# A change to a kernel

A Trainium2 kernel in raw Bass. Each change is traced through the code before it is run; then its result is given, and at the end why.

## The inputs

From the reference program:

~~~python
D_MODEL = 1024
BATCH = 1
SEQ = 256
DEPTH = 2
N_META = 16
N_HEADS = 16
N_KV_HEADS = 4
HEAD_DIM = 64
GROUP = N_HEADS // N_KV_HEADS
WINDOW = 128
BLOCK = 128
ATTN_SCALE = 1.0 / math.sqrt(HEAD_DIM)
Q_DIM = N_HEADS * HEAD_DIM
KV_DIM = N_KV_HEADS * HEAD_DIM
QKV_DIM = Q_DIM + 2 * KV_DIM
NEG_INF = -1e30
NUM_BUCKETS = 32
MAX_EXACT = NUM_BUCKETS // 2
MAX_DISTANCE = 128
RWKV_HEAD = 64
RWKV_HEADS = D_MODEL // RWKV_HEAD
D_DECAY_LORA = 64
D_AAA_LORA = 64
D_GATE_LORA = 160
GN_EPS = 64e-5
D_FF = int(round(8 * D_MODEL / 3 / 256)) * 256
N_EXPERTS = 8
TOP_K = 2
D_FF_EXPERT = 7 * D_MODEL // 2
ALPHA = (2 * DEPTH) ** 0.25
BETA = (8 * DEPTH) ** -0.25
LN_EPS = 1e-5
N_ATTN = (DEPTH + 1) // 2
N_RWKV = DEPTH // 2
kernel_name = "hybrid_swa_sink_rwkv7_moe_deepnorm"
~~~

The reference program's inputs, by name, type and shape:

~~~text
x: float32 [1, 256, 1024]
meta_tokens: float32 [16, 1024]
rel_bias: float32 [32, 16]
ln_mix_g: float32 [2, 1024]
ln_mix_b: float32 [2, 1024]
ln_ffn_g: float32 [2, 1024]
ln_ffn_b: float32 [2, 1024]
attn_w_qkv: float32 [1, 1024, 1536]
attn_b_qkv: float32 [1, 1536]
attn_sinks: float32 [1, 16]
attn_w_o: float32 [1, 1024, 1024]
rwkv_mu: float32 [1, 6, 1024]
rwkv_w0: float32 [1, 1024]
rwkv_w1: float32 [1, 1024, 64]
rwkv_w2: float32 [1, 64, 1024]
rwkv_a0: float32 [1, 1024]
rwkv_a1: float32 [1, 1024, 64]
rwkv_a2: float32 [1, 64, 1024]
rwkv_g1: float32 [1, 1024, 160]
rwkv_g2: float32 [1, 160, 1024]
rwkv_k_k: float32 [1, 1024]
rwkv_k_a: float32 [1, 1024]
rwkv_r_k: float32 [1, 16, 64]
rwkv_w_rkv: float32 [1, 3, 1024, 1024]
rwkv_lnx_g: float32 [1, 1024]
rwkv_lnx_b: float32 [1, 1024]
rwkv_w_o: float32 [1, 1024, 1024]
ffn_w_gu: float32 [1, 1024, 5632]
ffn_w_down: float32 [1, 2816, 1024]
moe_router: float32 [1, 1024, 8]
moe_w_gu: float32 [1, 8, 1024, 7168]
moe_w_down: float32 [1, 8, 3584, 1024]
~~~

## The kernel

This version passes the check below. Parts that the changes do not touch are left out, as marked.

~~~python
from contextlib import ExitStack
import numpy as np
import concourse.bass as bass
from concourse import mybir
from concourse.alu_op_type import AluOpType as ALU
F32, I32 = mybir.dt.float32, mybir.dt.int32
F32R = mybir.dt.float32r
ACT = mybir.ActivationFunctionType
AX = mybir.AxisListType
P = 128
D = 1024
KC = D // P
N_META, SEQ = 16, 256
T = N_META + SEQ
HEADS, KV_HEADS, HD = 16, 4, 64
WINDOW = 128
D_FF, D_FFE, EXPERTS = 2816, 3584, 8
FT, FTE = D_FF // P, D_FFE // P
ALPHA = 4 ** 0.25
LN_EPS, GN_EPS = 1e-5, 64e-5
# ... lines 21 to 34 left out
KN_ALL = 515
# ... lines 36 to 42 left out
CH = 64
N_CH = 1 + SEQ // CH
START = [0] + [N_META + CH * i for i in range(SEQ // CH)]
TEXT = slice(N_META, T)
# ... lines 47 to 101 left out
GROUP = 512
# ... lines 103 to 115 left out
CAP = 96
TOKENS = T - N_META
TT = TOKENS // P
PASSES = -(-TOKENS // CAP)
HALF = EXPERTS // 2 * CAP
JOBS = 2 * KC
# ... lines 122 to 124 left out
def gn_scaled(k):
    return GN_ROOT + (1 if k == 0 else 2 * k)
# ... lines 127 to 132 stand in the diff
NORM_BANK = [4, 4, 0, 4]
BIG_SLOTS_AT, BIG_PUT, BIG_SCATTER = 0, 1, 1
BLK = 32
BLOCKS = CAP // BLK
MASKS = ["low2", "low2T", "upper_eq", "upper"] + [f"off{b}" for b in LEVELS] + ["eye64"]
def build(nc, A, OUT):
    ctx = ExitStack()
    with ctx:
        def sb(name, shape, dtype=F32):
            return ctx.enter_context(nc.sbuf_tensor(name, shape, dtype))
        def sem(name):
            return ctx.enter_context(nc.semaphore(name))
        ring = sb("ring", [P, SLOTS, TILES * P])
        h = sb("h", [P, KC, T])
        with nc.sbuf_tensor("z", [P, KC, T], F32) as z, nc.sbuf_tensor("sq", [P, KC, T], F32) as sq:
            pass
        z_r, sq_r = sb("z_rounded", [P, KC, T], F32R), sb("sq_rounded", [P, KC, T], F32R)
        rstd = sb("rstd", [P, T])
        eye = sb("eye", [P, P])
        ones_d = sb("ones_d", [P, P])
# ... lines 153 to 157 left out
        with nc.sbuf_tensor("arena", [P, ARENA], F32) as arena, nc.sbuf_tensor("spare", [P, SPARE], F32) as spare:
# ... lines 159 to 164 left out
        PS = ctx.enter_context(nc.psum_tensor("PS", [P, 8, 512], F32))
        scratch = nc.dram_tensor("bias_lines", (HEADS, 2 * LINE), F32, kind="Internal").ap()
        def carve(start, *shape, memory=arena):
            n = int(np.prod(shape))
            assert start + n <= memory.shape[1], (start, shape)
            v = memory[:, start:start + n]
            if len(shape) == 1:
                return v
            names = "abcde"[:len(shape)]
            return v.rearrange(f"p ({' '.join(names)}) -> p {' '.join(names)}", **dict(zip(names, shape)))
# ... lines 175 to 192 left out
        bias = carve(4196, HEADS * KN_ALL)
# ... lines 194 to 262 left out
        put = sb("put", [P, EXPERTS, TOKENS], F32R)
# ... lines 264 to 276 left out
        before = next_of(EXPERTS, EXPERTS)
# ... lines 278 to 281 left out
        place = next_of(TT, EXPERTS)
        slot_gate = next_of(EXPERTS)
        most = next_of(1)
        places = next_of(PASSES * CAP + P)
        numbers = places[:, 0:PASSES * CAP]
        tri = places[:, PASSES * CAP:PASSES * CAP + P]
        BIG_AT = ARENA - IN_ARENA * BIG
        assert WORK_AT + taken[0] <= BIG_AT and IN_ROWS * BIG <= 2 * TT * D
# ... lines 290 to 292 left out
        BIG_FREE = [[n for n in range(SL_MOE - SLOTS, SL_MOE)
                     if BIG * i < TILES * P * (n % SLOTS + 1) and TILES * P * (n % SLOTS) < BIG * (i + 1)]
# ... lines 295 to 300 stand in the diff
        hi_free, slab_used = sem("rounded_weights_used"), sem("slab_multiplied")
        first_part, first_hi = [sem(f"first_slab_part{i}") for i in range(3)], sem("first_slab_quarters_rounded")
# ... lines 303 to 313 left out
        hn_ps, hn_hi_set, hn_split = sem("tokens_T_in_psum"), sem("tokens_T_rounded"), sem("tokens_T_split")
        x_ps, x_kept_a, x_kept_v = sem("gathered_in_psum"), sem("gathered_kept_by_scalar"), sem("gathered_kept_by_vector")
# ... lines 316 to 325 left out
        s_bias = [sem(f"bias{t}_loaded") for t in range(len(Q_TILES))]
# ... lines 327 to 334 left out
        zsum = [sem(f"residual{i}_added") for i in range(4)]
        z_front = [sem(f"residual{i}_six_tiles_summed") for i in range(3)]
        ln_pe = [sem(f"ln{i}_sums") for i in range(4)]
        ln_dve = [sem(f"ln{i}_vector_steps") for i in range(4)]
        ln_act = [sem(f"ln{i}_scalar_steps") for i in range(4)]
# ... lines 340 to 352 left out
        picked = sem("picks_built")
        yn_rounded, yn_split = sem("expert_out_rounded"), sem("expert_out_split")
# ... lines 355 to 362 stand in the diff
        block = ctx.enter_context(nc.Block())
        @block.sync
        def _(sp):
            sp.dma_start(rbias[0:33, :], A["rel_bias"]).then_inc(s_attn, 16)
            sp.dma_start(onehot[0:33, :], A["onehot"]).then_inc(s_attn, 16)
            sp.dma_start(h[:, 0:4, :], A["h0"][:, 0:4, :]).then_inc(s_h0, 16)
            sp.dma_start(h[:, 4:KC, :], A["h0"][:, 4:KC, :]).then_inc(s_h0_rest, 16)
            for i in range(4):
                sp.dma_start(quarter(ring[:, 0, :], i), quarter(A["slabs"][0, :, :], i))\
                  .then_inc(loaded[0] if i == 3 else first_part[i], 16)
            for j in range(1, SLOTS):
                if j == SL_WO:
                    for s in s_bias:
                        sp.wait_ge(s, 32)
                sp.dma_start(ring[:, j, :], A["slabs"][j, :, :]).then_inc(loaded[j], 16)
            def more_slabs(first, last, used):
                whole = -(-first // SLOTS), last // SLOTS
                for n in range(first, SLOTS * whole[0]):
                    sp.wait_ge(used, n - SLOTS + 1)
                    sp.dma_start(ring[:, n % SLOTS, :], A["slabs"][n, :, :]).then_inc(loaded[n % SLOTS], 16)
                with sp.Fori(*whole) as i:
                    for j in range(SLOTS):
                        sp.wait_ge(used, SLOTS * i + (j - SLOTS + 1))
# ... lines 386 to 388 left out
                for n in range(SLOTS * whole[1], last):
                    sp.wait_ge(used, n - SLOTS + 1)
                    sp.dma_start(ring[:, n % SLOTS, :], A["slabs"][n, :, :]).then_inc(loaded[n % SLOTS], 16)
# ... lines 392 to 395 left out
            for j in range(len(IN_RING)):
                sp.wait_ge(slab_taken, max(BIG_FREE[j]) + 1)
                load_big(j, j)
            sp.wait_ge(slab_used, SL_MOE)
            for j in range(len(IN_RING), BIG_SLOTS - IN_ROWS):
                load_big(j, j)
            sp.wait_ge(x_ps, JOBS)
            for j in range(BIG_SLOTS - IN_ROWS, BIG_SLOTS):
                load_big(j, j)
            with sp.Fori(1, N_BIG // BIG_SLOTS) as i:
                for j in range(BIG_SLOTS):
                    sp.wait_ge(big_used, BIG_SLOTS * i + (j - BIG_SLOTS + 1))
                    load_big(j, BIG_SLOTS * i + j)
            sp.wait_ge(rt_dve, RT_FLAG)
            with sp.If(sp.value_load(flag[0:1, 0:1]) > 0):
                with sp.Fori(0, PASSES - 1) as i:
                    for j in range(BIG_SLOTS):
                        sp.wait_ge(big_used, N_BIG * i + (N_BIG + j - BIG_SLOTS + 1))
                        if j == BIG_SLOTS - IN_ROWS:
                            sp.wait_ge(x_ps, JOBS * i + 2 * JOBS)
                        load_big(j, j)
                    with sp.Fori(1, N_BIG // BIG_SLOTS) as c:
# ... lines 418 to 427 stand in the diff
            pool.dma_start(sinks[:, :], A["sinks"].broadcast_to([P, HEADS])).then_inc(s_sinks, 16)
            pool.dma_start(vec[:, :], A["vecs"]).then_inc(s_early, 16)
            pool.dma_start(eye[:, :], A["squares"][:, 0:P]).then_inc(s_early, 16)
# ... lines 431 to 436 left out
            for t, (q0, qn, kn) in enumerate(Q_TILES):
                at = 1
                for s, k0, k1 in KEYS[t]:
                    src = bass.AP(tensor=scratch.tensor, offset=s * LINE + T - q0 - qn + k0,
                                  ap=[[1, qn], [2 * LINE, HEADS], [1, k1 - k0]])
                    pool.dma_start(bias_of(t)[0:qn, :, at:at + k1 - k0], src).then_inc(s_bias[t], 16)
                    at = at + k1 - k0
# ... lines 444 to 447 left out
            pool.dma_start(ones_d[:, :], A["squares"][:, P:2 * P]).then_inc(s_const, 16)
            pool.dma_start(same_head[:, :], A["squares"][:, 2 * P:3 * P]).then_inc(s_const, 16)
            pool.dma_start(mean_head[:, :], A["squares"][:, 3 * P:4 * P]).then_inc(s_const, 16)
            pool.dma_start(masks[:, :, :], A["masks"]).then_inc(s_const, 16)
            pool.dma_start(to_head[:, :, :], A["to_head"]).then_inc(s_const, 16)
            pool.dma_start(from_head[:, :, :], A["from_head"]).then_inc(s_const, 16)
# ... lines 454 to 467 left out
            def sum_front(l):
                cols = columns_of(l)
                pool.wait_ge(zsum[l], 2)
                pool.tensor_tensor(out=sq[:, KC - 1, cols], in0=z[:, 0, cols], in1=z[:, 1, cols], op=ALU.add)\
                    .then_inc(z_front[l], 1)
                for m in range(2, FRONT):
                    pool.wait_ge(zsum[l], m + 1)
# ... lines 475 to 479 left out
            pool.dma_start(lora1[:, :, :], A["lora1"]).then_inc(s_lora1, 16)
            pool.dma_start(w2a2, A["lora2"][:, 0, :]).then_inc(s_lora2, 16)
            pool.dma_start(g2[:, :, :], A["lora2"][:, 1:3, :]).then_inc(s_lora2, 16)
# ... lines 483 to 487 left out
            for part, c, *level in order:
# ... lines 489 to 492 left out
                if part == "first":
                    for g in range(2):
                        at = (slice(None), slice(4 * g, 4 * g + 4), slice(0, n))
# ... lines 496 to 498 left out
                    for g in range(2):
                        at = (slice(None), slice(4 * g, 4 * g + 4), slice(0, n))
# ... lines 501 to 503 left out
                elif part == "level":
                    for g in range(2):
                        at = (slice(None), slice(4 * g, 4 * g + 4), slice(0, n))
                        if len(levels_done) >= 2:
                            pool.wait_ge(c_pe, PT[("u", *levels_done[-2], g)])
                        pool.tensor_tensor(out=otm[len(levels_done) % 2][at], in0=ltm[q][at],
                                           in1=mask(f"off{LEVELS[level[0]]}"), op=ALU.mult).then_inc(c_pool, 1)
                    levels_done.append((c, level[0]))
                elif part == "x" and c:
                    at = (slice(None), slice(None), slice(START[c], START[c] + n))
                    pool.tensor_tensor(out=z[at], in0=r_[at], in1=k_[at], op=ALU.mult).then_inc(rk_steps, 1)
                    pool.wait_ge(rk_steps, c)
                    pool.tensor_tensor(out=z[at], in0=z[at], in1=v_all("r_k", n), op=ALU.mult).then_inc(rk_set, 1)
            for m in range(KC):
                pool.wait_ge(gn_dve, GN_NORMED + m)
                pool.tensor_tensor(out=gated_y[:, m, TEXT], in0=r_[:, m, TEXT], in1=g_[:, m, TEXT], op=ALU.mult)\
                    .then_inc(gn_pool, 1)
            sum_front(2)
            pool.wait_ge(slab_used, SL_MOE)
            pool.dma_start(router[:, :, :], A["router"]).then_inc(s_router, 16)
# ... lines 524 to 529 stand in the diff
                def mm(out, w, x, start, stop):
                    return pe.matmul(out, x, w, start=start, stop=stop) if tokens_stay else \
# ... lines 532 to 563 left out
            def layer_norm(l):
                cols = columns_of(l)
                n = (cols.stop - cols.start) // 4
                if l < 3:
                    pe.wait_ge(z_front[l], FRONT - 1)
                    mm = pe.matmul(PS[:, 0, cols], ones_d[:, :], sq[:, KC - 1, cols], start=True, stop=False)
                    if l == 0:
                        mm.then_inc(gu_free, 2)
                    for k in range(FRONT, KC):
                        pe.wait_ge(zsum[l], k + 1)
                        mm = pe.matmul(PS[:, 0, cols], ones_d[:, :], z[:, k, cols], start=False, stop=k == KC - 1)
                    mm.then_inc(ln_pe[l], 1)
                for k in range(KC):
                    pe.wait_ge(ln_act[l], k + 1)
                    for j in range(4):
                        mm = pe.matmul(PS[32 * j:32 * j + 32, 1, 0:n], ones_d[:, 0:32], by_group(sq[:, k, cols])[:, j, :],
                                       start=k == 0, stop=k == KC - 1)
                mm.then_inc(ln_pe[l], 1)
                if l < 3:
                    keep_clock(10, 7)
                pe.wait_ge(ln_dve[l], KC + 2)
                for j in range(4):
                    mm = pe.matmul(PS[:, NORM_BANK[l] + j, 0:n], ones_d[32 * j:32 * j + 1, :], rstd[32 * j:32 * j + 1, 0:n],
                                   start=True, stop=True)
                mm.then_inc(ln_pe[l], 1)
                if l == 1:
                    keep_clock(12, 3)
# ... lines 591 to 642 left out
            def transposes(u):
# ... lines 644 to 648 left out
                for p in range(2):
                    for i, (_, n) in enumerate(parts):
                        at = qn * (len(parts) * p + i)
# ... lines 652 to 752 left out
            for i, (name, m) in enumerate(ITEMS):
                at = slice(P * m, P * (m + 1))
# ... lines 755 to 828 left out
            def per_head(g, b, n_out, width, *pairs, col=0):
                for m in range(4 * g, 4 * g + 4):
                    at = col + CH * (m - 4 * g)
# ... lines 832 to 867 left out
            for part, c, *level in order:
                n, q = tokens_of(c), c % 2
                last = len(levels_of(c)) - 1
                if part == "first":
                    A, B, K, V = (rows_of(x, c) for x in (kk, a_, k_, v_))
# ... lines 873 to 958 left out
            for k in range(KC):
                pe.wait_ge(ln_act[2], LN_READY + k)
# ... lines 961 to 979 left out
            def gather(o):
                def rows_of(j, rows, first):
                    half, k = divmod(j, KC)
                    for t in range(TT):
                        mm = pe.matmul(PS[:, X_BANK[j % 8], 0:HALF], rows[:, t, P * k:P * k + P],
                                       pick[:, t, 4 * half:4 * half + 4, :].rearrange("p e c -> p (e c)"),
                                       start=first and t == 0, stop=not first and t == TT - 1)
                    return mm
                pe.wait_ge(hn_hi_set, TT * o + TT)
# ... lines 989 to 991 left out
                pe.wait_ge(hn_split, TT * o + TT)
                for j in range(2):
                    rows_of(j, hn_lo, False).then_inc(x_ps, 1)
# ... lines 995 to 1000 stand in the diff
                        pe.wait_ge(x_kept_v if j % 2 else x_kept_a, KC * o + (j // 2 - 3))
                    rows_of(j, hn_hi, True)
                    rows_of(j, hn_lo, False).then_inc(x_ps, 1)
            def gates_of_slots(o):
                pe.wait_ge(rt_dve, RT_GATES)
                for e in range(EXPERTS):
                    for t in range(TT):
                        mm = pe.matmul(PS[0:CAP, 4, 2 * EXPERTS * e:2 * EXPERTS * (e + 1)], pick[:, t, e, :],
                                       gates_hl[:, t, :, :].rearrange("p i e -> p (i e)"), start=t == 0, stop=t == TT - 1)
                mm.then_inc(slots_ps, 1)
            def slots_to_tokens(o):
                pe.wait_ge(slots_kept, o + 1)
                for e in range(EXPERTS):
                    for t in range(TT):
                        mm = pe.transpose(PS[0:CAP, 4 + e // 2, TOKENS * (e % 2) + P * t:TOKENS * (e % 2) + P * (t + 1)],
                                          pick[:, t, e, :].bitcast(F32), eye[:, :])
                mm.then_inc(put_ps, 1)
# ... lines 1018 to 1033 stand in the diff
                        for j, piece in w:
                            mm = pe.matmul(out(j, b), x(b), piece, start=first(b), stop=last, skip_group_check=True)
                    return mm
                def quad(j):
                    return slice(BLK * j, BLK * (j + 1))
                def gate_or_up(i, w):
# ... lines 1040 to 1046 stand in the diff
                        pe.wait_ge(gate_used, GROUPS * q + 1)
                    if i % PH == 0 and phase == 3:
                        pe.wait_ge(rows_set, GROUPS * q + 1)
                    for c in range(2):
                        k = 2 * (i % PH) + c
                        mm = pieces(lambda j, b: PS[quad(j), bank + b, 0:PIECE],
                                    lambda b: x_all[:, k, CAP * e + BLK * b:CAP * e + BLK * (b + 1)],
                                    [(j, w[:, PIECE * (QUADS * c + j):PIECE * (QUADS * c + j + 1)]) for j in range(QUADS)],
                                    lambda b: k == 0, k == KC - 1)
# ... lines 1056 to 1062 stand in the diff
                        tiles.setdefault(t, []).append((j, w[:, OUT_PIECE * x:OUT_PIECE * (x + 1)]))
                    for t, parts in tiles.items():
# ... lines 1065 to 1086 left out
            gather(0)
            for e in range(EXPERTS):
# ... lines 1089 to 1107 stand in the diff
                act.wait_ge(loaded[n % SLOTS], 16 * (n // SLOTS + 1))
                if n >= 2:
                    act.wait_ge(hi_free, n - 1)
                    act.wait_ge(slab_taken, n - 1)
                act.activation(w_hi[:, n % 2, :], ring[:, n % SLOTS, :], ACT.Copy).then_inc(hi_set, 1)
            def round_quarter(n, i):
# ... lines 1114 to 1117 left out
                act.activation(quarter(w_hi[:, n % 2, :], i), quarter(ring[:, n % SLOTS, :], i), ACT.Copy)\
                   .then_inc(hi_set if i == 3 else part_hi, 1)
            def layer_norm(l):
                cols = columns_of(l)
                for k in range(KC):
                    act.wait_ge(ln_dve[l], k + 1)
                    act.activation(sq[:, k, cols], z[:, k, cols], ACT.Square).then_inc(ln_act[l], 1)
                act.wait_ge(ln_dve[l], 9)
                n = (cols.stop - cols.start) // 4
                act.activation(rstd[:, 0:n], rstd[:, 0:n], ACT.Sqrt).then_inc(ln_act[l], 1)
                if l == 0:
                    for k in range(KC):
                        act.wait_ge(ln_dve[l], 11 + k)
                        act.activation(h_hi[:, k, :], z[:, k, :], ACT.Identity, bias=v_of(f"b{l}", k))\
                           .then_inc(h_hi_set, 1)
                for k in range(KC):
                    act.wait_ge(ln_dve[l], 11 + k)
                    act.activation(h[:, k, cols], z[:, k, cols], ACT.Identity, bias=v_of(f"b{l}", k))\
                       .then_inc(ln_act[l], 1)
            act.wait_ge(s_h0, 16)
            for k in range(KC):
                if k == 4:
                    act.wait_ge(s_h0_rest, 16)
                act.activation(sq_r[:, k, :], h[:, k, :], ACT.Copy).then_inc(h_hi_set, 1)
# ... lines 1142 to 1149 left out
            for j in range(2):
                act.activation(kx[:, j, 1:T + 1], PS[:, j, 0:T], ACT.Identity, bias=v_of("b_k", j)).then_inc(qkv_kept, 1)
            act.wait_ge(qkv_kept, 2)
            act.wait_ge(s_ones, 2)
            act.activation(kx_last[:, :, 0:17], kx[:, :, 0:17], ACT.Copy).then_inc(qkv_kept, 1)
            act.activation(kx_last[:, :, 17:KN_MAX], kx[:, :, 65:T + 1], ACT.Copy).then_inc(qkv_kept, 1)
# ... lines 1156 to 1166 left out
            def exps(u):
                q0, qn, kn = Q_TILES[UNITS[u][0]]
                act.wait_ge(sc_dve, 2 * (u + 1))
                for p in range(2):
                    a = act.activation(pr[0:qn, u % 4, p, 0:kn + 1], pr[0:qn, u % 4, p, 0:kn + 1], ACT.Exp, scale=-1.0,
                                       bias=mn[0:qn, u % 4, p:p + 1], accum_out=den[0:qn, u % 4, p:p + 1])
# ... lines 1173 to 1233 left out
            for i, (name, m) in enumerate(ITEMS):
# ... lines 1235 to 1237 left out
                out, bias = (cum, "w0") if name == "w" else (a_, "a0")
# ... lines 1239 to 1274 left out
            for part, c, *level in order:
                n, q = tokens_of(c), c % 2
                i = level[0] if level else 0
                at = {"x": 4, "sa": 6, "y": 4, "level": 0, "first": 2}.get(part)
# ... lines 1279 to 1284 left out
                for g in range(2):
# ... lines 1286 to 1296 left out
                    act.activation(out, rows, ACT.Copy).then_inc(c_act, 1)
# ... lines 1298 to 1303 left out
            for m in range(KC):
                act.wait_ge(gn_dve, GN_NORMED + m)
                act.activation(sq[:, m, TEXT], r_[:, m, TEXT], ACT.Square).then_inc(gn_act, 1)
            act.wait_ge(gn_dve, GN_SUM)
            act.activation(rstd[:, 0:CH], rstd[:, 0:CH], ACT.Sqrt).then_inc(gn_act, 1)
            round_slab(SL_O2 + 1)
            for k in range(KC):
                act.wait_ge(gn_dve, gn_out(k))
                act.activation(out_hi[:, k, TEXT], r_[:, k, TEXT], ACT.Copy).then_inc(out_hi_set, 1)
# ... lines 1313 to 1315 left out
            def round_rows(o):
                for t in range(TT):
                    act.wait_ge(hn_ps, TT * o + (t + 1))
                    act.activation(hn_hi[:, t, :].rearrange("p (b c) -> p b c", b=2), PS[:, 2 * t:2 * t + 2, :],
                                   ACT.Copy).then_inc(hn_hi_set, 1)
            def keep_gathered(o):
                for j in range(0, JOBS, 2):
                    half, k = divmod(j, KC)
                    act.wait_ge(x_ps, JOBS * o + (j + 1))
                    act.activation(x_all[:, k, HALF * half:HALF * (half + 1)], PS[:, X_BANK[j % 8], 0:HALF],
                                   ACT.Copy).then_inc(x_kept_a, 1)
            def expert(o, q, e):
                if e:
                    round_out(q - 1, e - 1)
                else:
                    act.wait_ge(put_ps, o + 1)
                    for c in range(2):
                        act.activation(put[0:CAP, 4 * c:4 * c + 4, :].rearrange("p (b e) t -> p b (e t)", b=2),
                                       PS[0:CAP, 4 + 2 * c:6 + 2 * c, :], ACT.Copy).then_inc(put_kept, 1)
# ... lines 1335 to 1339 left out
            def round_out(q, e):
                act.wait_ge(big_used, BIG_EXPERT * q + BIG_EXPERT)
                for j in (0, 2):
                    for b in range(BLOCKS):
                        a = act.activation(*moved(j, b), ACT.Copy)
                    a.then_inc(y_moved_a, 1)
                gate = slot_gate[0:CAP, e:e + 1]
                for i in range(2):
                    at = slice(GROUP * i, GROUP * (i + 1))
# ... lines 1349 to 1363 stand in the diff
                with act.Fori(1, PASSES) as i:
                    round_rows(i)
# ... lines 1366 to 1373 stand in the diff
                def __init__(self, s, n=0):
                    self.s, self.n = s, n
                def step(self, ins):
                    self.n = self.n + 1
                    ins.then_inc(self.s, 1)
                    dve.wait_ge(self.s, self.n)
                def mark(self, ins):
                    self.n = self.n + 1
                    ins.then_inc(self.s, 1)
            tt = lambda o, a, b, op=ALU.mult: dve.tensor_tensor(out=o, in0=a, in1=b, op=op)
# ... lines 1384 to 1389 left out
            def left(lo, x, hi, wait, value, done):
                dve.wait_ge(wait, value)
                tt(lo, x, hi.bitcast(F32), ALU.subtract).then_inc(done, 1)
            def residual(l, base, chunks, cols=slice(0, T), first_bank=0):
                slabs = KC * chunks // TILES
                for n in range(slabs):
                    dve.wait_ge(slab_used, base + n + 1)
                    for m in range(KC):
                        if (chunks * (m + 1) - 1) // TILES == n:
                            dve.scalar_tensor_tensor(out=z[:, m, cols], in0=h[:, m, cols], scalar=ALPHA,
                                                     in1=PS[:, (m + first_bank) % 8, cols],
                                                     op0=ALU.mult, op1=ALU.add).then_inc(zsum[l], 1)
                    if base + n + 2 < SL_MOE and n < slabs - 1:
                        split_slab(base + n + 2)
            def layer_norm(l):
                s = Steps(ln_dve[l])
                dve.wait_ge(ln_pe[l], 1)
                dve.wait_ge(zsum[l], 8 if l < 3 else 4 * EXPERTS + 1)
                cols = columns_of(l)
                for k in range(KC):
                    s.mark(dve.tensor_tensor(out=z[:, k, cols], in0=z[:, k, cols], in1=PS[:, 0, cols], op=ALU.subtract))
                dve.wait_ge(ln_pe[l], 2)
                n, bank = (cols.stop - cols.start) // 4, NORM_BANK[l]
                s.mark(dve.tensor_scalar(rstd[:, 0:n], PS[:, 1, 0:n], LN_EPS, 1.0 / D ** 2, ALU.add, ALU.mult))
                dve.wait_ge(ln_act[l], 9)
                s.step(dve.reciprocal(rstd[:, 0:n], rstd[:, 0:n]))
                dve.wait_ge(ln_pe[l], 3)
                for k in range(KC):
                    s.mark(dve.scalar_tensor_tensor(out=by_group(z[:, k, cols]), in0=by_group(z[:, k, cols]),
                                                    scalar=v_of(f"g{l}", k), in1=PS[:, bank:bank + 4, 0:n],
                                                    op0=ALU.mult, op1=ALU.mult))
                    if l == 0 and k:
                        split_normed(k - 1)
                if l == 0:
                    split_normed(KC - 1)
                    split_slab(SL_GU + 1)
            def split_normed(k):
                dve.wait_ge(h_hi_set, KC + k + 1)
                dve.wait_ge(ln_dve[0], 11 + k)
                dve.scalar_tensor_tensor(out=h_lo[:, k, :], in0=z[:, k, :], scalar=v_of("b0", k),
                                         in1=h_hi[:, k, :].bitcast(F32), op0=ALU.add, op1=ALU.subtract).then_inc(h_split, 1)
# ... lines 1431 to 1622 left out
            def step(ins):
                ins.then_inc(c_dve, 1)
                steps.append(ins)
# ... lines 1626 to 1631 left out
            for part, c, *level in order:
# ... lines 1633 to 1646 left out
                if part == "first":
                    at = MASKS.index("upper_eq")
# ... lines 1649 to 1691 left out
            def scale(k):
# ... lines 1693 to 1734 left out
            def split_rows(o, t):
                dve.wait_ge(hn_hi_set, TT * o + (t + 1))
                two_banks = lambda x: x.rearrange("p (b c) -> p b c", b=2)
                tt(two_banks(hn_lo[:, t, :]), PS[:, 2 * t:2 * t + 2, :], two_banks(hn_hi[:, t, :]).bitcast(F32),
                   ALU.subtract).then_inc(hn_split, 1)
            def build_picks(first, half):
                four = [P, TT, EXPERTS // 2, CAP]
                at = slice(4 * half, 4 * half + 4)
                tt(pick[:, :, at, :], first.unsqueeze(1).unsqueeze(1).broadcast_to(four),
                   place[:, :, at].unsqueeze(3).broadcast_to(four), ALU.is_equal).then_inc(picked, 1)
            def keep_gathered(o):
                for j in range(1, JOBS, 2):
                    half, k = divmod(j, KC)
                    dve.wait_ge(x_ps, JOBS * o + (j + 1))
# ... lines 1749 to 1770 left out
            def keep_slot_gates(o):
                dve.wait_ge(slots_ps, o + 1)
                at = 2 * EXPERTS + 1
                dve.tensor_copy(slot_gate[0:CAP, :], PS[0:CAP, 4, 0:at * EXPERTS - EXPERTS:at]).then_inc(pads, 1)
                dve.wait_ge(pads, o + 1)
                tt(slot_gate[0:CAP, :], slot_gate[0:CAP, :], PS[0:CAP, 4, EXPERTS:at * EXPERTS:at], ALU.add)\
                    .then_inc(slots_kept, 1)
            def split_out(q, e):
# ... lines 1779 to 1783 left out
                for i in range(2):
                    at = slice(GROUP * i, GROUP * (i + 1))
                    dve.wait_ge(yn_rounded, 2 * q + (i + 1))
                    dve.scalar_tensor_tensor(out=yn_lo[0:CAP, at], in0=y_rows[0:CAP, at], scalar=slot_gate[0:CAP, e:e + 1],
                                             in1=yn_hi[0:CAP, at].bitcast(F32), op0=ALU.mult, op1=ALU.subtract)\
# ... lines 1789 to 1798 stand in the diff
                    add_out(q - 1, 0)
                    add_out(q - 1, 1)
                else:
                    keep_slot_gates(o)
                for g in range(GROUPS):
                    dve.wait_ge(gated, GROUPS * q + (g + 1))
                    tt(hid, hid, PS[:, 0:BLOCKS, 0:PIECE]).then_inc(gate_used, 1)
                    dve.wait_ge(gate_used, GROUPS * q + (g + 1))
                    dve.wait_ge(big_used, BIG_EXPERT * q + 2 * PH * (g + 1))
                    tt(hid, hid, PS[:, 3:3 + BLOCKS, 0:PIECE]).then_inc(rows_set, 1)
                    dve.wait_ge(rows_set, GROUPS * q + (g + 1))
# ... lines 1810 to 1816 stand in the diff
            add_out(EXPERTS - 1, 0)
            add_out(EXPERTS - 1, 1)
            with dve.If(dve.value_load(flag[0:1, 0:1]) > 0):
                with dve.Fori(1, PASSES) as i:
                    split_rows(i, 0)
                    split_rows(i, 1)
                    build_picks(numbers[:, bass.ds(CAP * i, CAP)], 0)
                    build_picks(numbers[:, bass.ds(CAP * i, CAP)], 1)
                    keep_gathered(i)
                    for e in range(EXPERTS):
                        expert(i, EXPERTS * i + e, e)
# ... lines 1828 to 1836 stand in the diff
def tiles_of(w):
    k, m = w.shape
    return w.reshape(k // P, P, m // P, P).transpose(2, 0, 1, 3).reshape(-1, P, P)
def gate_up_tiles(w):
    k, f = w.shape
    t = w.reshape(k // P, P, 2, f // 2 // P, P).transpose(3, 2, 0, 1, 4)
    return t.reshape(-1, P, P)
def chunked(v):
    return v.reshape(-1, P).T
def t5_buckets():
    n = np.arange(T)
    f = np.maximum(n, 1).astype(np.float32)
    large = 16 + (np.log(f / np.float32(16)) / np.float32(np.log(8.0)) * np.float32(16)).astype(np.int32)
# ... lines 1850 to 1868 left out
    before = np.broadcast_to((np.arange(8)[None, :] < np.arange(8)[:, None]).astype(np.float32), (P, 8, 8))
# ... lines 1870 to 1883 left out
def layout(x, meta_tokens, rel_bias, ln_mix_g, ln_mix_b, ln_ffn_g, ln_ffn_b, attn_w_qkv, attn_b_qkv, attn_sinks,
# ... lines 1885 to 1904 left out
    lora1 = np.concatenate([rwkv_w1[0], rwkv_a1[0], rwkv_g1[0]], 1).reshape(KC, P, 288).transpose(1, 0, 2)
    lora2 = np.zeros((P, 3, D), np.float32)
    lora2[0:64, 0], lora2[64:, 0] = rwkv_w2[0], rwkv_a2[0]
    lora2[:, 1], lora2[:, 2] = rwkv_g2[0][0:P], np.tile(rwkv_g2[0][P:], (4, 1))
    h0 = np.concatenate([meta_tokens, x[0]], 0)
    return {
        "h0": h0.T.reshape(KC, P, T).transpose(1, 0, 2),
        "slabs": np.concatenate(parts, 0),
        "moe": np.concatenate(moe, 0),
        "vecs": np.concatenate([chunked(v) for v in vecs], 1),
        "rel_bias": np.concatenate([rel_bias[:, order], np.full((1, HEADS), NEG, np.float32)], 0),
        "b_v": bqkv[None, D + 256:],
# ... lines 1917 to 1922 stand in the diff
    import concourse.bacc as bacc
    from concourse.bass_utils import run_bass_kernel_spmd
    nc = bacc.Bacc("TRN2", target_bir_lowering=False, num_devices=1)
# ... lines 1926 to 1932 stand in the diff
~~~

## The check

Each version is built for the chip and then run in the instruction-level simulator with its race detector on. The run must end, and the outputs must be finite and agree with the reference within bounds. A version can fail by a data race, a semaphore race, a deadlock, NaN or inf, wrong values, a read of memory that it has not written, or a refusal by the build. The simulator fills memory that was never written with NaN and refuses most reads of bytes that still belong to an earlier tile.

## Change 1, to the kernel above

~~~diff
--- before.py
+++ after.py
@@ -127,6 +127,7 @@
 def gn_out(k):
     return GN_ROOT + (2 * k + 3 if k < KC - 1 else 2 * KC)
 LN_READY = 10
+LAST_SCALED = 10
 FRONT = 6
 ARENA = 28800
 SPARE = 2496
@@ -295,6 +296,12 @@
                     for i in IN_RING]
         sq_flat = sq_r[:, :, :].rearrange("p k t -> p (k t)")
         pick = sq_flat[:, 0:TT * EXPERTS * CAP].rearrange("p (t e c) -> p t e c", t=TT, e=EXPERTS)
+        z_rows = z[:, :, :].rearrange("p k t -> p (k t)")[:, 0:TT * D].rearrange("p (t d) -> p t d", t=TT)
+        gb = carve(0, 2, D, memory=spare)
+        stats, mean_var = rstd[:, 0:24].rearrange("p (t c) -> p t c", t=TT), rstd[:, 24:28].rearrange("p (t c) -> p t c", t=TT)
+        off_mean, warm = rstd[:, 28:30], rstd[:, 30:31]
+        def last_part(c):
+            return c % TT, slice(GROUP * (c // TT), GROUP * (c // TT + 1))
         yn_hi, yn_lo = sq_flat[:, 0:D], sq_flat[:, D:2 * D]
         loaded = [sem(f"slab_loaded{j}") for j in range(SLOTS)]
         hi_set, slab_taken = sem("slab_rounded"), sem("slab_split")
@@ -355,8 +362,11 @@
         y_moved_a, y_moved_v = sem("out_rows_moved_by_scalar"), sem("out_rows_moved_by_vector")
         slots_ps, slots_kept = sem("slot_gates_in_psum"), sem("slot_gates_kept")
         put_ps, put_kept = sem("puts_in_psum"), sem("puts_kept")
-        summed_again = sem("last_norm_summed_again")
         s_out = sem("out_stored")
+        z_rows_set = sem("scaled_rows_of_tokens_set")
+        s_last_norm = sem("last_norm_rows_loaded")
+        last_dve, last_act = sem("last_norm_vector_steps"), sem("last_norm_scalar_steps")
+        last_pool, last_out_set = sem("last_norm_gpsimd_parts"), sem("last_norm_vector_parts")
         def moved(j, b):
             return (y_rows[BLK * b:BLK * (b + 1), OUT_PIECE * j:OUT_PIECE * (j + 1)],
                     PS[BLK * j:BLK * (j + 1), 6 + b // 2, OUT_PIECE * (b % 2):OUT_PIECE * (b % 2 + 1)])
@@ -418,10 +428,14 @@
                         for j in range(BIG_SLOTS):
                             sp.wait_ge(big_used, N_BIG * i + BIG_SLOTS * c + (N_BIG + j - BIG_SLOTS + 1))
                             load_big(j, BIG_SLOTS * c + j)
-            for k in range(0, KC, 2):
-                sp.wait_ge(ln_act[3], LN_READY + k + 1)
-                sp.dma_start(OUT[:, k:k + 2, :], h[:, k:k + 2, N_META:T]).then_inc(s_out, 16)
-            sp.wait_ge(s_out, 16 * KC // 2)
+            for c in range(4):
+                t, at = last_part(c)
+                if c % 2:
+                    sp.wait_ge(last_out_set, c // 2 + 1)
+                else:
+                    sp.wait_ge(last_pool, c // 2 + 1)
+                sp.dma_start(OUT[:, t, at], z_rows[:, t, at]).then_inc(s_out, 16)
+            sp.wait_ge(s_out, 16 * 4)
         @block.gpsimd
         def _(pool):
             pool.dma_start(bv[0:1, :], A["b_v"]).then_inc(s_bv, 16)
@@ -524,6 +538,14 @@
             pool.dma_start(before[:, :, :], A["before"]).then_inc(s_router, 16)
             pool.dma_start(places, A["places"][:, 0:PASSES * CAP + P]).then_inc(s_router, 16)
             pool.dma_start(ones[:, :], A["places"][:, PASSES * CAP + P:]).then_inc(s_router, 16)
+            pool.wait_ge(x_ps, JOBS)
+            pool.dma_start(gb[:, :, :], A["last_norm"].unsqueeze(0).broadcast_to([P, 2, D])).then_inc(s_last_norm, 16)
+            pool.wait_ge(s_last_norm, 16)
+            for c in (0, 2):
+                t, at = last_part(c)
+                pool.wait_ge(last_dve, LAST_SCALED + c)
+                pool.tensor_tensor(out=z_rows[:, t, at], in0=z_rows[:, t, at], in1=gb[:, 1, at], op=ALU.add)\
+                    .then_inc(last_pool, 1)
         @block.tensor
         def _(pe):
             def products(n, b, width, pieces, tokens_stay=False, before=None, whole=True):
@@ -995,6 +1017,8 @@
                 for j in range(2, JOBS):
                     if j == KC:
                         pe.wait_ge(picked, 2 * o + 2)
+                    if j in (2, 4):
+                        pe.wait_ge(z_rows_set, j // 2)
                     if j == 6:
                         pe.wait_ge(rt_dve, RT_FLAG)
                     if j >= 8:
@@ -1018,16 +1042,12 @@
             def scatter(q, e, part):
                 pe.wait_ge(yn_split, 2 * q + (part + 1))
                 bank = 4 + 2 * part
-                for m in range(4 * part, 4 * part + 4):
-                    out = PS[:, bank + m % 4 // 2, TOKENS * (m % 2):TOKENS * (m % 2 + 1)]
-                    pe.matmul(out, yn_hi[0:CAP, P * m:P * m + P], put[0:CAP, e, :], start=True, stop=False)
-                    mm = pe.matmul(out, yn_lo[0:CAP, P * m:P * m + P], put[0:CAP, e, :], start=False, stop=True)
+                at = slice(GROUP * part, GROUP * (part + 1))
+                for t in range(TT):
+                    to = put[0:CAP, e, P * t:P * (t + 1)]
+                    pe.matmul(PS[:, bank + t, :], to, yn_hi[0:CAP, at], start=True, stop=False)
+                    mm = pe.matmul(PS[:, bank + t, :], to, yn_lo[0:CAP, at], start=False, stop=True)
                 mm.then_inc(scattered, 1)
-            def sums_of_last_norm(added):
-                for k in range(KC):
-                    pe.wait_ge(zsum[3], added + k // 2 + 1)
-                    mm = pe.matmul(PS[:, 0, TEXT], ones_d[:, :], z[:, k, TEXT], start=k == 0, stop=k == KC - 1)
-                return mm
             def expert(o, q, e):
                 def pieces(out, x, w, first, last):
                     for b in range(BLOCKS):
@@ -1040,7 +1060,7 @@
                     phase, bank = i // PH, 3 * (i // PH % 2)
                     if i == PH:
                         if e:
-                            pe.wait_ge(zsum[3], 4 * q - 1)
+                            pe.wait_ge(zsum[3], 4 * q - 2)
                         else:
                             pe.wait_ge(put_kept, 2 * o + 2)
                     if i % PH == 0 and phase == 2:
@@ -1056,7 +1076,7 @@
                     return mm
                 def down(i, w):
                     if i == 0 and e:
-                        pe.wait_ge(zsum[3], 4 * q + 1)
+                        pe.wait_ge(zsum[3], 4 * q)
                     first, tiles = BIG // OUT_PIECE * i, {}
                     for x in range(BIG // OUT_PIECE):
                         t, j = divmod(first + x, QUADS)
@@ -1089,19 +1109,16 @@
                 expert(0, e, e)
             scatter(EXPERTS - 1, EXPERTS - 1, 0)
             scatter(EXPERTS - 1, EXPERTS - 1, 1)
-            sums_of_last_norm(4 * EXPERTS - 3).then_inc(ln_pe[3], 1)
             with pe.If(pe.value_load(flag[0:1, 0:1]) > 0):
                 with pe.Fori(1, PASSES) as i:
                     tokens_to_rows(0)
                     tokens_to_rows(1)
-                    pe.wait_ge(zsum[3], 4 * EXPERTS * i + 1)
+                    pe.wait_ge(zsum[3], 4 * EXPERTS * i)
                     gather(i)
                     for e in range(EXPERTS):
                         expert(i, EXPERTS * i + e, e)
                     scatter(EXPERTS * i + (EXPERTS - 1), EXPERTS - 1, 0)
                     scatter(EXPERTS * i + (EXPERTS - 1), EXPERTS - 1, 1)
-                sums_of_last_norm(4 * EXPERTS * PASSES - 3).then_inc(summed_again, 1)
-            layer_norm(3)
         @block.scalar
         def _(act):
             def round_slab(n):
@@ -1349,15 +1366,29 @@
                     act.wait_ge(y_moved_a, 2 * q + (i + 1))
                     act.wait_ge(y_moved_v, 2 * q + (i + 1))
                     act.activation(yn_hi[0:CAP, at], y_rows[0:CAP, at], ACT.Copy, scale=gate).then_inc(yn_rounded, 1)
+            def scale_rows(t):
+                act.wait_ge(hn_split, t + 1)
+                return act.activation(z_rows[:, t, :].rearrange("p (b c) -> p b c", b=2), PS[:, 2 * t:2 * t + 2, :],
+                                      ACT.Copy, scale=ALPHA)
+            def last_norm():
+                act.wait_ge(last_dve, LAST_SCALED - 3)
+                act.activation(mean_var[:, :, 1], mean_var[:, :, 1], ACT.Sqrt).then_inc(last_act, 1)
+                for c in range(4):
+                    t, at = last_part(c)
+                    act.wait_ge(last_dve, LAST_SCALED - 1)
+                    act.activation(z_rows[:, t, at], z_rows[:, t, at], ACT.Identity, bias=off_mean[:, t:t + 1],
+                                   scale=mean_var[:, t, 1:2]).then_inc(last_act, 1)
             round_rows(0)
-            act.activation(z[:, :, TEXT], h[:, :, TEXT], ACT.Copy, scale=ALPHA).then_inc(zsum[3], 1)
             act.wait_ge(rt_dve, RT_EXP)
             act.activation(ex[:, :, :], ex[:, :, :], ACT.Exp).then_inc(rt_act, 1)
+            scale_rows(0).then_inc(z_rows_set, 1)
             act.wait_ge(rt_act, 1)
             act.activation(hid[:, 0, 0:1], ex[:, 0, 0:1], ACT.Sigmoid)
+            scale_rows(1).then_inc(z_rows_set, 1)
             keep_gathered(0)
             for e in range(EXPERTS):
                 expert(0, e, e)
+            act.activation(warm, warm, ACT.Sqrt)
             round_out(EXPERTS - 1, EXPERTS - 1)
             act.wait_ge(rt_dve, RT_FLAG)
             with act.If(act.value_load(flag[0:1, 0:1]) > 0):
@@ -1366,8 +1397,9 @@
                     keep_gathered(i)
                     for e in range(EXPERTS):
                         expert(i, EXPERTS * i + e, e)
+                    act.activation(warm, warm, ACT.Sqrt)
                     round_out(EXPERTS * i + (EXPERTS - 1), EXPERTS - 1)
-            layer_norm(3)
+            last_norm()
         @block.vector
         def _(dve):
             class Steps:
@@ -1789,10 +1821,9 @@
                        .then_inc(yn_split, 1)
             def add_out(q, part):
                 dve.wait_ge(scattered, 2 * q + (part + 1))
-                for i in range(2):
-                    m = 4 * part + 2 * i
-                    at = z[:, m:m + 2, N_META:T]
-                    tt(at, at, PS[:, 4 + 2 * part + i, :].rearrange("p (m t) -> p m t", m=2), ALU.add).then_inc(zsum[3], 1)
+                for t in range(TT):
+                    at = z_rows[:, t, GROUP * part:GROUP * (part + 1)]
+                    tt(at, at, PS[:, 4 + 2 * part + t, :], ALU.add).then_inc(zsum[3], 1)
             def expert(o, q, e):
                 if e:
                     split_out(q - 1, e - 1)
@@ -1810,7 +1841,7 @@
                     dve.transpose(hid_T[:, g, :, :].rearrange("p b c -> p (b c)"), hid.rearrange("p b c -> p (b c)"))\
                        .then_inc(hidT_set, 1)
             keep_gathered(0)
-            dve.wait_ge(zsum[3], 1)
+            dve.wait_ge(z_rows_set, TT)
             for e in range(EXPERTS):
                 expert(0, e, e)
             split_out(EXPERTS - 1, EXPERTS - 1)
@@ -1828,9 +1859,43 @@
                     split_out(EXPERTS * i + (EXPERTS - 1), EXPERTS - 1)
                     add_out(EXPERTS * i + (EXPERTS - 1), 0)
                     add_out(EXPERTS * i + (EXPERTS - 1), 1)
-                dve.wait_ge(summed_again, 1)
-                dve.wait_ge(zsum[3], 4 * EXPERTS * PASSES + 1)
-            layer_norm(3)
+                dve.wait_ge(zsum[3], 4 * EXPERTS * PASSES)
+            dve.wait_ge(zsum[3], 4 * EXPERTS)
+            s = Steps(last_dve)
+            for c in range(4):
+                t, at = last_part(c)
+                ins = dve.bn_stats(out=stats[:, t, 6 * (c // TT):6 * (c // TT) + 6], in_=z_rows[:, t, at])
+                if c == 3:
+                    s.step(ins)
+                else:
+                    s.mark(ins)
+            for t in range(TT):
+                ins = dve.bn_aggr(out=mean_var[:, t, :], in_=stats[:, t, :])
+                if t:
+                    s.step(ins)
+                else:
+                    s.mark(ins)
+            s.step(dve.tensor_scalar(mean_var[:, :, 1], mean_var[:, :, 1], LN_EPS, None, ALU.add))
+            dve.wait_ge(last_act, 1)
+            s.step(dve.reciprocal(mean_var[:, :, 1], mean_var[:, :, 1]))
+            s.step(dve.scalar_tensor_tensor(out=off_mean, in0=mean_var[:, :, 0], scalar=-1.0, in1=mean_var[:, :, 1],
+                                            op0=ALU.mult, op1=ALU.mult))
+            assert s.n == LAST_SCALED - 1
+            dve.wait_ge(s_last_norm, 16)
+            def scale_part(c):
+                t, at = last_part(c)
+                dve.wait_ge(last_act, c + 2)
+                s.mark(tt(z_rows[:, t, at], z_rows[:, t, at], gb[:, 0, at]))
+            def shift_part(c):
+                t, at = last_part(c)
+                dve.wait_ge(last_dve, LAST_SCALED + c)
+                tt(z_rows[:, t, at], z_rows[:, t, at], gb[:, 1, at], ALU.add).then_inc(last_out_set, 1)
+            scale_part(0)
+            scale_part(1)
+            shift_part(1)
+            scale_part(2)
+            scale_part(3)
+            shift_part(3)
 def slabs_of(tiles):
     n = tiles.shape[0] // TILES
     return tiles.reshape(n, TILES, P, P).transpose(0, 2, 1, 3).reshape(n, P, TILES * P)
@@ -1917,6 +1982,7 @@
         "sinks": attn_sinks[:, order],
         "lora1": lora1, "lora2": lora2,
         "router": moe_router[0].reshape(KC, P, EXPERTS).transpose(1, 0, 2),
+        "last_norm": np.stack([ln_ffn_g[1], ln_ffn_b[1]], 0),
         **constants(),
     }
 def kernel(**inputs):
@@ -1926,7 +1992,7 @@
     arrays = {f"in_{n}": np.ascontiguousarray(a) for n, a in
               layout(**{n: np.asarray(a) for n, a in inputs.items()}).items()}
     A = {n[3:]: nc.dram_tensor(n, a.shape, F32, kind="ExternalInput").ap() for n, a in arrays.items()}
-    out = nc.dram_tensor("out", (P, KC, SEQ), F32, kind="ExternalOutput").ap()
+    out = nc.dram_tensor("out", (P, TT, D), F32, kind="ExternalOutput").ap()
     build(nc, A, out)
     got = run_bass_kernel_spmd(nc, [arrays], core_ids=[0]).results[0]["out"]
-    return np.ascontiguousarray(got.transpose(2, 1, 0).reshape(1, SEQ, D))
+    return np.ascontiguousarray(got.transpose(1, 0, 2).reshape(1, SEQ, D))
~~~

### Trace

1. Hunks in order.
 - `LAST_SCALED = 10` is added. `z_rows` views the first 2048 of z's 2176 floats, `gb` takes 2048 floats of `spare`, and `stats`, `mean_var`, `off_mean`, `warm` take rstd columns 0:24, 24:28, 28:30, 30:31.
 - `summed_again` goes. Six semaphores come: `z_rows_set`, `s_last_norm`, `last_dve`, `last_act`, `last_pool`, `last_out_set`.
 - sync stores four token-row parts.
 - gpsimd loads `gb` and shifts parts 0 and 2.
 - PE: `gather` waits on `z_rows_set`. `scatter` swaps its operands, banks 4 to 7. `zsum[3]` waits drop by one. `sums_of_last_norm` and `layer_norm(3)` are removed.
 - Scalar: `scale_rows`, `warm`, `last_norm`.
 - Vector: `add_out` by token tile, bn statistics, scale and shift.
 - Host: input `last_norm`, output shape `(P, TT, D)`, transpose `(1, 0, 2)`.

2. Shapes of the views. z is 8*272 = 2176 floats and TT*D = 2048, so `z_rows` fits. `carve(0, 2, D, memory=spare)` ends at 2048, under 2496. Statistics need 2*12 = 24 columns and mean and variance 4. These are all inside rstd's 272 columns and do not overlap.

3. Is every byte of `z_rows` written before `add_out`? `scale_rows(t)` writes 1024 columns from `PS[:, 2 * t:2 * t + 2, :]`, the same layout `round_rows` reads. Two calls cover 2048 columns. Vector holds `dve.wait_ge(z_rows_set, TT)` before the first expert, and only the scalar engine increments that semaphore. Earlier users of z belong to norm 2, whose h output precedes the transposes behind `hn_ps`; `round_rows(0)` already waited on that.

4. PSUM during `scale_rows`. Scalar reads banks 0 and 1 after `hn_split` 1, and banks 2 and 3 after `hn_split` 2, so vector's `split_rows` read of the same pair has completed. Can PE overwrite them? It holds `z_rows_set >= 1` at j=2 and `>= 2` at j=4. Jobs 0 and 1 come before those waits, and `X_BANK` is left out. Their banks cannot be confirmed; nothing printed shows them in 0 to 3.

5. Cycle question. At j=2 PE needs scalar past Exp. Exp waits only for `rt_dve` RT_EXP, and `scale_rows` for `hn_split`, which follows `round_rows(0)`. PE's earlier j=0 step already demands `hn_split` 2, and the picks it multiplies need the routing result. Neither scalar step waits on `x_ps`, because `keep_gathered(0)` comes after both. No cycle appears. In later passes the two waits are already met.

6. `scatter` operands: stationary `put[0:CAP, e, 128 tokens]` is 96x128 and moving `yn_hi[0:CAP, at]` is 96x512. The output is 128x512 fp32, exactly one 2 KiB bank. Bank `4 + 2*part + t` gives 4,5 and then 6,7. Each bank has one group, start on the hi product and stop on the lo product, which keeps the `first_mm` rule of the Trainium skill's PSUM page. `add_out` reads bank `4 + 2 * part + t` into `z_rows[:, t, GROUP * part:...]`, matching token tile and feature half.

7. `zsum[3]` counts. The scalar increment is gone, and `add_out` gives 2 per part and 4 per expert.
 - q=1: PE's up phase writes banks 3 to 5 and waits 4*1-2 = 2, exactly part 0 of expert 0. `down` waits 4, both parts.
 - q=7: 26 and 28. End of pass: 32.
 - Extra pass i=1 waits 32 before `gather`; i=2 waits 64. Vector ends at 4*8*3 = 96.
 Without extra passes vector waits 32 before the statistics. All increments are vector's, so each value has one meaning.

8. Removed `sums_of_last_norm` used to hold PE until all additions were made. Can `tokens_to_rows` in an extra pass now run too early? Its rows land in banks 0 to 3, as `round_rows` shows, while pending `add_out` reads are in 4 to 7. Gate and up readers of 0 to 3 precede the last `yn_split`, which `scatter` waited on, in vector order. `gather(i)`, which can touch higher banks, stays behind the zsum wait. Picks overlay `yn_hi`, but vector builds them after its `scattered` waits. h, the transposed source, is not altered by the MoE.

9. `warm` reads rstd column 30, last written by vector in norm 2 as a positive reciprocal and ordered through `ln_dve[2]`. Sqrt stays finite. In an extra pass it rereads scalar's own write; between them `round_out` waits on `y_moved_a`, which a later scalar instruction increments, and the scalar queue is strict FIFO. The column is disjoint from vector's new statistics.

10. Count of `last_dve`: four bn_stats (wait 4), two bn_aggr (5, then wait 6), eps add 7. Scalar waits `LAST_SCALED - 3` = 7, Sqrt, `last_act` 1. Vector then does reciprocal 8 and off_mean 9; the assertion of 9 holds. Scalar waits 9 and emits `last_act` 2 to 5. `scale_part(c)` waits c+2 and marks 10+c. Shifts 1 and 3 wait 11 and 13; gpsimd waits 10 and 12. Each producer is met once.

11. Arithmetic. Parts c=0,2 are the halves of t=0 and c=1,3 those of t=1; 512 columns each, six outputs each. scale is 1/sqrt(var+eps) and bias is -mean times it, then times g plus b. `np.stack([ln_ffn_g[1], ln_ffn_b[1]], 0)` gives g at index 0 and b at index 1, as used. All operands are fp32 in SBUF; gpsimd touches no PSUM.

12. Stores. sync waits `last_pool` 1, `last_out_set` 1, `last_pool` 2, `last_out_set` 2 for c=0..3, then 64 on `s_out`. Output [p, t, d] transposed by (1,0,2) gives token 128t+p.

13. `gb` in `spare`: does anything live there after `x_ps` reaches 16? The other carvings of `spare` are left out, so this is open. The load itself is ordered: gpsimd and vector both wait `s_last_norm` 16. Broadcasting the source is allowed, as a DMA source may repeat.

14. Weighing. Counts, banks, shapes and final ordering close on printed lines. The riskiest access is scalar's new PSUM read before gather reuses the banks, closed for jobs 2 onward by `pe.wait_ge(z_rows_set, j // 2)`. The unseen tenants of `spare` are the residual doubt. The forecast is a pass.

Verdict before the run: it passes the check (chance of passing: 80 in 100).

### Result

The version failed with a data race.

~~~text
RaceCondition: Single-core race (core 0)
WRITE(put) without proper synchronization with prior op WRITE(spare) that updates last_norm_rows_loaded to 16, but this WRITE only waited on last_norm_rows_loaded >= 0. The prior op is SDMA packets on SWDGE queue 0 (qPoolDynamic) engines 0,1,2,3,4,5,6,7,8,9,10,11,12,13,14,15 (#29 on engine 0).
Prior Instruction I-676 :  PL DMACopy wait:S[gathered_in_psum]>=16 out=[dt.float32@spare_set:[[2496, 128], [1, 2048]]] in=[dt.float32@in_last_norm_set:[[0, 128], [1, 2048]]] queue=qPoolDynamic mode=Copy oob_is_err=True cce_op=AluOpType.bypass single_packet=False ant_dge_precooked=False  update:S[last_norm_rows_loaded]+=16
Current Instruction I-19454 : ACT Activation wait:S[puts_in_psum]>=1 out=[dt.float32r@put_set:[[2048, 96], [1, 1024]]] in=[dt.float32@PS_set+2048:[[4096, 96], [1, 1024]], 0, 1, 0] func=ActivationFunctionType.Copy  update:S[puts_kept]++1
~~~

## Trying a fix

The prior line is gpsimd's DMA of 2048 floats into `spare`, the change's `gb`, sent after `gathered_in_psum` 16. The current line is scalar's copy into `put` after `puts_in_psum` 1; it has waited for none of `last_norm_rows_loaded`. The race means `put` shares bytes with the early handle `spare`, likely because it is allocated after `spare` closed. `put` is filled after `gather(0)`, read by every `scatter`, and refilled in each extra pass, so waiting before the copy would only let one destroy the other. `gb` has to arrive after the last reader: `scattered` 2*8 = 16, or 2*8*3 = 48 with extra passes. Moving the load to sync supplies that, because its printed `If` already separates the branches; free room for a separate `gb` is not shown.

~~~diff
--- before.py
+++ after.py
@@ -429,4 +429,7 @@
                             sp.wait_ge(big_used, N_BIG * i + BIG_SLOTS * c + (N_BIG + j - BIG_SLOTS + 1))
                             load_big(j, BIG_SLOTS * c + j)
+                sp.wait_ge(scattered, 2 * EXPERTS * PASSES)
+            sp.wait_ge(scattered, 2 * EXPERTS)
+            sp.dma_start(gb[:, :, :], A["last_norm"].unsqueeze(0).broadcast_to([P, 2, D])).then_inc(s_last_norm, 16)
             for c in range(4):
                 t, at = last_part(c)
@@ -539,6 +542,4 @@
             pool.dma_start(places, A["places"][:, 0:PASSES * CAP + P]).then_inc(s_router, 16)
             pool.dma_start(ones[:, :], A["places"][:, PASSES * CAP + P:]).then_inc(s_router, 16)
-            pool.wait_ge(x_ps, JOBS)
-            pool.dma_start(gb[:, :, :], A["last_norm"].unsqueeze(0).broadcast_to([P, 2, D])).then_inc(s_last_norm, 16)
             pool.wait_ge(s_last_norm, 16)
             for c in (0, 2):
~~~

PE waits for `put_kept` before using `put`, and the last `scattered` increment follows its last read, so the new load follows both kinds of access. Sync waits 48 inside its branch or 16 outside it; neither depends on `gb`, so no cycle forms. Gpsimd and vector still wait for `s_last_norm` 16. The remaining risks are an unseen tenant of `spare` that outlives the scatters, and a later fault in the norm that the race hid. Chance of passing: 85 in 100.

The patched version passed the check.

The pass confirms that the load behind `scattered` clears the reported race and hides no second fault from this check; the patched version was not run on a chip. The patch cures the fault. It gives up the overlap of the load with the experts; vector's wait for `s_last_norm` before `scale_part` is unchanged. The output does not show whether the run took the branch with the wait for 48.

## Why change 1 failed

A write over a DMA's destination must be ordered after that DMA's completion, for instance by its own wait on the full count or through another engine that waited, and the message shows that scalar's copy was not; the Trainium skill's DMA page agrees that only the full 16 means the data has landed. Here both contents are needed, so their lifetimes must also be apart. Before the change no printed line loaded `spare` during the experts, so `put` had no such rival. A chip would be harmed either way (not run).

The trace in hindsight. Step 13 went wrong. It asked only about "The other carvings of `spare`", called that open, and added "The load itself is ordered" after checking only the readers of `gb`. Step 2 had checked size alone: "under 2496".

The printed code shows `PS = ctx.enter_context(...)` back at the outer indentation, so `arena` and `spare` had been released before `put = sb("put", [P, EXPERTS, TOKENS], F32R)`. The same release and reuse likely stands at `z`, `sq` and `z_rounded`, `sq_rounded`. That made a later-allocated tensor the first suspect to test, though its address is not printed.

Step 14 then ranked the PSUM read by `scale_rows` as the riskiest access and left `spare` as residual doubt. The recounts of `zsum[3]` and `last_dve` in steps 7 and 10 hold, as do the banks of `scatter` in step 6.

To carry over. When a change places a new buffer in a region whose `with` block has closed, check every tensor allocated afterwards for shared bytes and compare lifetimes, not only other views of that region. A size check and waits before the new buffer's readers do not protect it from another writer.
